# Query rope path rebuilt in transposed layout: feature-major projection, transposed cos/sin tables, stacking through DRAM, and two schedule edits around it

A Trainium2 kernel in Tile, reviewed for correctness before it was run.

## The reference

~~~python
import jax, jax.numpy as jnp
from jax import lax
import numpy as np
D_MODEL = 2048
BATCH = 1
SEQ = 512
DEPTH = 2
MEM_TOKENS = 256
EPS = 1e-6
ROPE_THETA = 10000.0
Q_BLOCK = 128
MLA_HEADS = D_MODEL // 256
QK_NOPE_DIM = 128
QK_ROPE_DIM = 64
QK_HEAD_DIM = QK_NOPE_DIM + QK_ROPE_DIM
V_HEAD_DIM = 128
Q_LORA_RANK = D_MODEL // 4
KV_LORA_RANK = D_MODEL // 8
MLA_WIDTH = MLA_HEADS * V_HEAD_DIM
CONV_WIDTH = D_MODEL // 4
CONV_K = 3
MEM_HEADS = 4
MEM_HEAD_DIM = D_MODEL // 16
MEM_WIDTH = MEM_HEADS * MEM_HEAD_DIM
MIX_WIDTH = MLA_WIDTH + CONV_WIDTH + MEM_WIDTH
IN_SPLITS = (Q_LORA_RANK, KV_LORA_RANK, QK_ROPE_DIM, CONV_WIDTH, CONV_WIDTH, CONV_WIDTH, MEM_WIDTH, MIX_WIDTH)
IN_COLS = Q_LORA_RANK + KV_LORA_RANK + QK_ROPE_DIM + 3 * CONV_WIDTH + MEM_WIDTH + MIX_WIDTH
kernel_name = "hybrid_mla_shortconv_memory_encoder"
def rmsnorm(x, g):
    x32 = x.astype(jnp.float32)
    y = x32 * lax.rsqrt(jnp.mean(x32 * x32, axis=-1, keepdims=True) + EPS)
    return (y * g.astype(jnp.float32)).astype(x.dtype)
def rope_tables(positions):
    inv_freq = 1.0 / (ROPE_THETA ** (jnp.arange(0, QK_ROPE_DIM, 2, dtype=jnp.float32) / QK_ROPE_DIM))
    ang = positions.astype(jnp.float32)[..., None] * inv_freq
    return jnp.cos(ang), jnp.sin(ang)
def apply_rope(x, cos, sin):
    half = x.shape[-1] // 2
    x32 = x.astype(jnp.float32)
    x1, x2 = x32[..., :half], x32[..., half:]
    return jnp.concatenate([x1 * cos - x2 * sin, x2 * cos + x1 * sin], axis=-1).astype(x.dtype)
def split_cols(z):
    idx = list(np.cumsum(IN_SPLITS)[:-1])
    return jnp.split(z, idx, axis=-1)
def mla_attention(q, k, v):
    b, s, h, dq = q.shape
    nb = s // Q_BLOCK
    scale = QK_HEAD_DIM ** -0.5
    qb = q.reshape(b, nb, Q_BLOCK, h, dq).transpose(1, 0, 2, 3, 4)
    def block(qi):
        sc = jnp.einsum('bqhd,bkhd->bhqk', qi, k).astype(jnp.float32) * scale
        p = jax.nn.softmax(sc, axis=-1).astype(v.dtype)
        return jnp.einsum('bhqk,bkhd->bqhd', p, v)
    o = lax.map(block, qb)
    return o.transpose(1, 0, 2, 3, 4).reshape(b, s, h * V_HEAD_DIM)
def short_gated_conv(gb, gc, xin, w):
    u = gc * xin
    up = jnp.pad(u, ((0, 0), (1, 1), (0, 0)))
    conv = up[:, :-2] * w[0] + up[:, 1:-1] * w[1] + up[:, 2:] * w[2]
    return gb * conv
def memory_attention(q, mem_n, w_mk, w_mv):
    b, m, _ = mem_n.shape
    mk = (mem_n @ w_mk).reshape(b, m, MEM_HEADS, MEM_HEAD_DIM)
    mv = (mem_n @ w_mv).reshape(b, m, MEM_HEADS, MEM_HEAD_DIM)
    sc = jnp.einsum('bshd,bmhd->bhsm', q, mk).astype(jnp.float32) * (MEM_HEAD_DIM ** -0.5)
    p = jax.nn.softmax(sc, axis=-1).astype(mv.dtype)
    o = jnp.einsum('bhsm,bmhd->bshd', p, mv)
    return o.reshape(b, q.shape[1], MEM_WIDTH)
def setup_inputs(seed: int = 0) -> dict:
    key = jax.random.key(seed)
    ks = jax.random.split(key, 16)
    f32 = jnp.float32
    def w(k, shape, fan_in):
        return jax.random.normal(k, shape, f32) * (fan_in ** -0.5)
    def gain(k, shape):
        return 1.0 + 0.02 * jax.random.normal(k, shape, f32)
    x = jax.random.normal(ks[0], (BATCH, SEQ, D_MODEL), f32)
    mem = jax.random.normal(ks[1], (BATCH, MEM_TOKENS, D_MODEL), f32)
    offset = jax.random.randint(ks[2], (BATCH, 1), 0, 4096, dtype=jnp.int32)
    positions = (offset + jnp.arange(SEQ, dtype=jnp.int32)[None, :]).astype(jnp.int32)
    return {
        "x": x,
        "mem": mem,
        "positions": positions,
        "pre_norm_g": gain(ks[3], (DEPTH, D_MODEL)),
        "w_in": w(ks[4], (DEPTH, D_MODEL, IN_COLS), D_MODEL),
        "q_norm_g": gain(ks[5], (DEPTH, Q_LORA_RANK)),
        "w_uq": w(ks[6], (DEPTH, Q_LORA_RANK, MLA_HEADS * QK_HEAD_DIM), Q_LORA_RANK),
        "kv_norm_g": gain(ks[7], (DEPTH, KV_LORA_RANK)),
        "w_ukv": w(ks[8], (DEPTH, KV_LORA_RANK, MLA_HEADS * (QK_NOPE_DIM + V_HEAD_DIM)), KV_LORA_RANK),
        "conv_w": w(ks[9], (DEPTH, CONV_K, CONV_WIDTH), CONV_K),
        "mem_norm_g": gain(ks[10], (DEPTH, D_MODEL)),
        "w_mk": w(ks[11], (DEPTH, D_MODEL, MEM_WIDTH), D_MODEL),
        "w_mv": w(ks[12], (DEPTH, D_MODEL, MEM_WIDTH), D_MODEL),
        "w_o": w(ks[13], (DEPTH, MIX_WIDTH, D_MODEL), MIX_WIDTH),
        "post_norm_g": gain(ks[14], (DEPTH, D_MODEL)),
    }
def reference(x, mem, positions, pre_norm_g, w_in, q_norm_g, w_uq, kv_norm_g, w_ukv, conv_w,
              mem_norm_g, w_mk, w_mv, w_o, post_norm_g):
    b, s, _ = x.shape
    cos, sin = rope_tables(positions)
    for l in range(DEPTH):
        h = rmsnorm(x, pre_norm_g[l])
        z = h @ w_in[l]
        q_lat, kv_lat, k_pe, gb, gc, xin, q_mem, gate = split_cols(z)
        q = (rmsnorm(q_lat, q_norm_g[l]) @ w_uq[l]).reshape(b, s, MLA_HEADS, QK_HEAD_DIM)
        q = jnp.concatenate([q[..., :QK_NOPE_DIM],
                             apply_rope(q[..., QK_NOPE_DIM:], cos[:, :, None, :], sin[:, :, None, :])], axis=-1)
        kv = (rmsnorm(kv_lat, kv_norm_g[l]) @ w_ukv[l]).reshape(b, s, MLA_HEADS, QK_NOPE_DIM + V_HEAD_DIM)
        k_nope, v = kv[..., :QK_NOPE_DIM], kv[..., QK_NOPE_DIM:]
        k_pe = apply_rope(k_pe, cos, sin)
        k = jnp.concatenate([k_nope, jnp.broadcast_to(k_pe[:, :, None, :], (b, s, MLA_HEADS, QK_ROPE_DIM))], axis=-1)
        a_out = mla_attention(q, k, v)
        c_out = short_gated_conv(gb, gc, xin, conv_w[l])
        mem_n = rmsnorm(mem, mem_norm_g[l])
        m_out = memory_attention(q_mem.reshape(b, s, MEM_HEADS, MEM_HEAD_DIM), mem_n, w_mk[l], w_mv[l])
        y = jnp.concatenate([a_out, c_out, m_out], axis=-1) * jax.nn.silu(gate)
        o = y @ w_o[l]
        x = x + rmsnorm(o, post_norm_g[l])
    return x
_drawn_inputs = setup_inputs
def setup_inputs(seed=0):
    import zlib
    import numpy as np
    out = dict(_drawn_inputs(seed))
    spreads = {}
    factors = {'q_norm_g': 8.0, 'kv_norm_g': 8.0, 'mem_norm_g': 8.0}
    for name, (base, spread) in spreads.items():
        noise = np.random.default_rng([zlib.crc32(name.encode()), seed]).standard_normal(out[name].shape)
        drawn = base * np.exp(spread * noise) if base else spread * noise
        out[name] = __import__('jax').numpy.asarray(drawn.astype(out[name].dtype))
    for name, factor in factors.items():
        out[name] = (out[name] * factor).astype(out[name].dtype)
    return out
~~~

## The kernel before

This version passed the check below.

Parts that the change does not touch are left out, as marked.

~~~python
import concourse.bass as bass
import concourse.tile as tile
from concourse import mybir
from concourse.masks import make_identity
F32 = mybir.dt.float32
F32R = mybir.dt.float32r
I32 = mybir.dt.int32
AF = mybir.ActivationFunctionType
ALU = mybir.AluOpType
AX = mybir.AxisListType
P = 128
D = 2048
S = 512
KT = D // P
NT = S // P
MT = 256
HEADS = 8
NOPE = 128
ROPE = 64
HALF = ROPE // 2
QR_ = 512
KVR = 256
EPS = 1e-6
O_Q, O_KV, O_PE = 0, 512, 768
O_GB, O_GC, O_XI, O_QM, O_G = 832, 1344, 1856, 2368, 2880
SC_MLA = 192 ** -0.5
SC_MEM = 128 ** -0.5
INV_FREQ = [
# ... lines 29 to 48 left out
MAGIC = 1.5 * 2.0 ** 23
TWO_PI = 6.283185307179586
PI_DOWN = 3.1415925
RAW, PIECES, SLABS = 8, 4, 19
class Unit:
    def __init__(self, key, loads=(), more=None, plus=None, alloc=None, gain=None, keep=None, other=None):
        self.key = key
        self.loads = loads
# ... lines 57 to 63 left out
class Program:
    def __init__(self, nc, raw, hi, lo, ahead=2, loads_ahead=6, more_ahead=5):
        self.nc = nc
        self.pools = raw, hi, lo
# ... lines 68 to 77 left out
    def begin_prep(self, n):
        return lambda: self.prep(n)
    def add(self, fn, units=(), room=0.0, ahead=None):
        self.steps.append((list(units), fn, room, self.ahead if ahead is None else ahead))
    def defer(self, cost, fn):
# ... lines 83 to 92 left out
    def run(self):
# ... lines 94 to 112 left out
        def load(upto):
            upto = max(upto, self.early)
            while at["load"] < min(upto, len(seq)):
                u = seq[at["load"]]
                if u.loads:
                    t = raw.tile([P, 1024], F32, tag="raw", name=f"wr{len(tiles)}")
# ... lines 119 to 122 left out
                if u.plus is not None:
                    t = raw.tile([P, 1024], F32, tag="raw", name=f"wr{len(tiles)}")
# ... lines 125 to 148 left out
        def prep(upto):
            while at["prep"] < min(upto, len(seq)):
# ... lines 151 to 165 left out
                if u.alloc is None:
                    hi = hip.tile([P, 1024], F32R, tag="wh", name=f"wh{c}")
                    lo = lop.tile([P, 1024], F32R, tag="wl", name=f"wl{c}")
# ... lines 169 to 171 left out
                if u.gain is None:
                    nc.scalar.copy(hi[:, :n], src)
                    flush()
                    def rest(c=c, n=n, src=src, hi=hi, lo=lo):
                        nc.vector.tensor_tensor(lo[:, :n], src, hi[:, :n].bitcast(F32), op=ALU.subtract)
                        if c in after and seq[after[c]].more is not None:
# ... lines 178 to 208 left out
def encoder(tc, x, mem, positions, pre_norm_g, w_in, q_norm_g, w_uq, kv_norm_g, w_ukv, conv_w,
# ... lines 210 to 214 left out
    def pool(name, bufs=1, **kw):
        return es.enter_context(tc.tile_pool(name=name, bufs=bufs, **kw))
    const = pool("const", reuse_waits="tile")
    stat = pool("stat", bufs=4, reuse_waits="tile")
    raw_p = pool("raw", bufs=RAW, reuse_waits="tile")
    hi_p = pool("hi", bufs=3, reuse_waits="tile")
    lo_p = pool("lo", bufs=3, reuse_waits="tile")
    piece = pool("piece", bufs=PIECES, reuse_waits="tile")
    slabs = pool("slabs", bufs=SLABS, reuse_waits="tile")
    banks = pool("banks", bufs=8, space=bass.MemoryType.PSUM)
    dram = pool("dram", space=bass.MemoryType.DRAM)
    pr = Program(nc, raw_p, hi_p, lo_p)
    add = pr.add
    G = {}
    n_id = [0]
    def nm(s):
        n_id[0] += 1
        return f"{s}_{n_id[0]}"
    def bank(name="ps", dt=F32):
        return banks.tile([P, 512], dt, tag="bank", name=nm(name))
    def slab(name, dt=F32):
        return slabs.tile([P, D], dt, tag="slab", name=nm(name))
    def scrap(name, w=512, dt=F32):
        return piece.tile([P, 512], dt, tag="piece", name=nm(name))[:, :w]
    def small(w=1, tag="st"):
        return stat.tile([P, w], F32, tag=tag, name=nm(tag))
    def mm3s(items, late=1):
        for turn in ((0, 0), (0, 1) if late == 0 else (1, 0), (1, 0) if late == 0 else (0, 1)):
            for ps, a, b, first, last, kw in items:
                nc.tensor.matmul(ps, a[turn[0]], b[turn[1]], start=first and turn == (0, 0),
                                 stop=last and turn == ((1, 0) if late == 0 else (0, 1)), **kw)
    def split_to(hi, lo, src):
        nc.scalar.copy(hi, src)
        nc.vector.tensor_tensor(lo, src, hi.bitcast(F32), op=ALU.subtract)
# ... lines 249 to 256 left out
    def setup():
        ident = scrap("ident", P)
        make_identity(nc, ident)
        identr = const.tile([P, P], F32R, name="identr")
        nc.vector.tensor_copy(identr, ident)
        mhalf = const.tile([P, 4], F32, name="mhalf")
        nc.gpsimd.memset(mhalf, -0.5)
        G.update(ident=identr.bitcast(F32), identr=identr, mhalf=mhalf, junk=const.tile([P, 512], mybir.dt.bfloat16, name="junk"))
# ... lines 265 to 273 left out
    def turn_constants():
# ... lines 275 to 280 left out
        cols = const.tile([P, m], F32, name="cols")
# ... lines 282 to 288 left out
    def positions_load():
        pi = G["posi"] = const.tile([P, NT], I32, name="posi")
        with nc.allow_non_contiguous_dma("positions"):
            nc.sync.dma_start(pi, positions.rearrange("o (t p) -> p (o t)", p=P))
        G["inv"] = const.tile([P, HALF], F32, name="inv")
        row(G["inv"], inv_freq)
    def tables():
        n = NT * HALF
        v = {}
        def begin():
            v["scr"] = slab("ropescr").rearrange("p (i n) -> p i n", n=n)
            pf = const.tile([P, NT], F32, name="posf")
# ... lines 301 to 317 left out
        def wave(shift):
            def g():
                q, f, tot, c = (v["scr"][:, i, :] for i in (2, 3, 4, 5))
                name = "cos2" if shift else "sin2"
                dst = G[name] = const.tile([P, NT, 2, HALF], F32, name=name)
# ... lines 323 to 346 left out
    LEFT = {"P1": "A11", "P2": "A12", "P3": "S4", "P4": "A22", "P5": "S1", "P6": "S2", "P7": "S3"}
# ... lines 348 to 381 left out
    FIRST = [["P1"], ["P2"], ["P5"], ["P6"], ["P3", "P7"], ["P4"]]
    HEAD = [["P1"], ["P2"], ["P5"], ["P6"], ["P3", "P7"], ["P4"]]
    STEADY = [["P1"], ["P5", "P2"], ["P6"], ["P3", "P7"], ["P4"]]
    SECOND = [["P2"], ["P1"], ["P5"], ["P6"], ["P3", "P7"], ["P4"]]
    FOUR = [["P2"], ["P1"], ["P3", "P5", "P6", "P7"], ["P4"]]
    def group(left, key, w, block, slot, passes, final, hold=None, by_two=False):
        bk = {}
        apart = passes is HEAD or passes is FIRST
        def unit(q, c):
            def of(name, *loads, more=None, plus=None, alloc=None, **kw):
                return Unit((key, name, c), [block(h, j, c) for h, j in loads],
                            None if more is None else block(*more, c), None if plus is None else block(*plus, c), alloc,
# ... lines 394 to 444 left out
        def banks_for(q):
# ... lines 446 to 449 left out
            else:
                bk[q] = [bank(q), bank(q)]
        def products(q, c, tt, ops):
            hi, lo = (a.rearrange("p (j c) -> p j c", j=2) for a in ops)
            pr.until(lambda: left.there(LEFT[q], 2 * c, tt))
# ... lines 455 to 459 left out
        def step(q, c):
# ... lines 461 to 470 left out
            return f
        def two(q, c):
            def f(*ops):
                banks_for(q)
# ... lines 475 to 563 left out
    def projection(l):
# ... lines 565 to 569 left out
        C = {}
# ... lines 571 to 596 left out
        L = G["left"]
# ... lines 598 to 611 left out
    def mem_rows():
        for t in range(2):
            hs = slab("mhs")
            normalise_rows(G.pop(f"mraw{t}"), hs)
            G[f"mhs{t}"] = hs
    def mem_turn(q):
        if q % 4 == 0:
            G.setdefault("mT", []).append((slab("mH", F32R), slab("mL", F32R)))
        ps = bank("mps")
        for j in range(2):
            for t in range(2):
                kt = 2 * q + j
                nc.tensor.transpose(ps[:, (2 * j + t) * P:(2 * j + t + 1) * P],
                                    G[f"mhs{t}"][:, kt * P:(kt + 1) * P], G["ident"])
        sl = slice((q % 4) * 512, (q % 4 + 1) * 512)
        split_to(G["mT"][-1][0][:, sl], G["mT"][-1][1][:, sl], ps)
        if q % 4 == 3 and depth > 1:
            for i in range(2):
                nc.gpsimd.dma_start(G["mTd"][2 * (q // 4) + i], G["mT"][-1][i].bitcast(F32))
    def mem_reload(i):
        t = slab(("mH", "mL")[i % 2], F32R)
        nc.gpsimd.dma_start(t, G["mTd"][i])
        if i % 2 == 0:
            G["mT half"] = t
        else:
            G.setdefault("mT", []).append((G.pop("mT half"), t))
    def mem_kt(kt, sl=slice(None)):
        return tuple(t.rearrange("p (k c) -> p k c", c=256)[:, kt % 8, sl] for t in G["mT"][kt // 8])
    def mem_steps(l):
        def unit(name, w, kp):
            return Unit((name, l, kp), [w[kp * 256:(kp + 1) * 256, :].rearrange("(a p) c -> p a c", p=P)],
                        gain=lambda: [G[f"gm_{l}"][:, 2 * kp + a:2 * kp + a + 1] for a in range(2)])
        def keys(kp):
            def f(wk):
                if kp == 0:
                    two = [bank("mk") for _ in range(2)]
                    G["mk"] = [two[i // 2][:, (i % 2) * MT:(i % 2 + 1) * MT] for i in range(4)]
                    G["mv"] = [bank("mv") for _ in range(2)]
                kh, kl = (a.rearrange("p (j c) -> p j c", j=2) for a in wk)
                mm3s([(G["mk"][i], (kh[:, j, i * P:(i + 1) * P], kl[:, j, i * P:(i + 1) * P]), mem_kt(2 * kp + j),
                       kp == 0 and j == 0 and i % 2 == 0, kp == 7 and j == 1, {"skip_group_check": True})
                      for i in range(4) for j in range(2)], 0 if kp else 1)
                if kp == 7:
                    km = G["Km"] = slab("Km", F32R).rearrange("p (s i c) -> p s i c", s=2, i=4)
                    for i in range(4):
                        split_to(km[:, 0, i, :], km[:, 1, i, :], G["mk"][i])
            return f
        def values(kp):
            def f(wv):
                vh, vl = (a.rearrange("p (j c) -> p j c", j=2) for a in wv)
                mm3s([(G["mv"][t], mem_kt(2 * kp + j, slice(t * P, (t + 1) * P)), (vh[:, j, :], vl[:, j, :]),
                       kp == 0 and j == 0, kp == 7 and j == 1, {}) for t in range(2) for j in range(2)])
                if kp < 7:
                    return
                vm = G["Vm"] = slab("Vm", F32R).rearrange("p (s t c) -> p s t c", s=2, t=2)
                for t in range(2):
                    split_to(vm[:, 0, t, :], vm[:, 1, t, :], G["mv"][t])
                G.pop("mT")
                if l > 0:
                    for n in ("Km", "Vm"):
                        d = G[n + "d"] = dram.tile([P, D], F32, name=f"{n}d{l}")
                        nc.gpsimd.dma_start(d, G.pop(n).rearrange("p a b c -> p (a b c)").bitcast(F32))
            return f
        return [s for kp in range(8) for s in ((keys(kp), [unit("mk", w_mk[l], kp)], 0.8),
                                               (values(kp), [unit("mv", w_mv[l], kp)], 0.8))]
    def mem_fetch():
        for n, k in (("Km", 4), ("Vm", 2)):
            t = slab(n, F32R)
            nc.gpsimd.dma_start(t, G[n + "d"])
            G[n] = t.rearrange("p (s i c) -> p s i c", s=2, i=k)
    def turn4(view, j, dst=None):
        ps = bank("tps")
        for t in range(NT):
            nc.tensor.transpose(ps[:, t * P:(t + 1) * P], view(t)[:, j * P:(j + 1) * P], G["ident"])
        return ps
    def y_slab(k):
        if k not in G["ys"]:
            G["ys"][k] = slab("y").rearrange("p (j c) -> p j c", j=4)
        return G["ys"][k]
    def gate_turn(j, view, c):
# ... lines 692 to 695 left out
    def conv_turn(l, c, C):
        def f():
            u = turn4(lambda t: C["gc"][:, t, :], c)
            y, w = y_slab(2)[:, c, :], G[f"cw{l}"]
            nc.vector.tensor_scalar_mul(y, u, w[:, 1, c:c + 1])
            nc.vector.scalar_tensor_tensor(y[:, 1:], u[:, :S - 1], w[:, 0, c:c + 1], y[:, 1:], op0=ALU.mult, op1=ALU.add)
            nc.vector.scalar_tensor_tensor(y[:, :S - 1], u[:, 1:], w[:, 2, c:c + 1], y[:, :S - 1],
                                           op0=ALU.mult, op1=ALU.add)
            g = turn4(lambda t: C["gb"][:, t, :], c)
            nc.vector.tensor_tensor(y, y, g, op=ALU.mult)
        return f
    def qm_turn(j, C):
        def f():
            if j == 0:
                G["Qm"] = tuple(slab(n, F32R).rearrange("p (i c) -> p i c", i=4) for n in ("QmH", "QmL"))
            ps = turn4(lambda t: C["qm"][:, t, :], j)
            hi, lo = G["Qm"][0][:, j, :], G["Qm"][1][:, j, :]
            nc.scalar.activation(hi, ps, AF.Copy, scale=SC_MEM)
            nc.vector.scalar_tensor_tensor(lo, ps, SC_MEM, hi.bitcast(F32), op0=ALU.mult, op1=ALU.subtract)
        return f
    def normalise(views, n, by=None):
        junk = scrap("junk", n)
        ssq = small(NT, "ssq4")
        for t, v in enumerate(views):
            nc.scalar.activation(junk, v, AF.Square, accum_out=ssq[:, t:t + 1])
        r = rsqrt_mean(ssq, n, NT)
        if by:
            nc.gpsimd.tensor_scalar(r, r, by, None, op0=ALU.mult)
        for t, v in enumerate(views):
            nc.vector.tensor_scalar_mul(v, v, r[:, t:t + 1])
    def latents_begin(l, C):
# ... lines 727 to 730 left out
    def k_rope(C):
        m = scrap("kpm").rearrange("p (b t s i) -> p b t s i", b=2, t=NT, s=2)
        m1, m2 = m[:, 0], m[:, 1]
        for t in range(NT):
            kp = C["lat"][t][:, O_PE:O_PE + ROPE].rearrange("p (s i) -> p s i", s=2)
            nc.vector.tensor_tensor(m1[:, t], kp, G["cos2"][:, t], op=ALU.mult)
            for s in range(2):
                nc.vector.tensor_tensor(m2[:, t, s, :], kp[:, 1 - s, :], G["sin2"][:, t, s, :], op=ALU.mult)
        nc.vector.tensor_tensor(m1, m1, m2, op=ALU.add)
        kr = m1.rearrange("p t s i -> p t (s i)")
        krA = scrap("krA", dt=F32R).rearrange("p (t d i) -> p t d i", t=NT, d=2)
        krB = scrap("krB", dt=F32R).rearrange("p (t d i) -> p t d i", t=NT, d=2)
        for d in range(2):
            nc.scalar.copy(krA[:, :, d, :], kr)
            nc.vector.tensor_tensor(krB[:, :, d, :], kr, krA[:, :, d, :].bitcast(F32), op=ALU.subtract)
        G["kr"] = krA, krB
    def k_rope_turn():
        kab = slab("KAB", F32R)
        for n, src in enumerate(G["kr"]):
            ps = bank("krps", F32R)
            for t in range(NT):
                nc.tensor.transpose(ps[:, t * P:(t + 1) * P], src[:, t].rearrange("p d i -> p (d i)"), G["identr"])
            nc.scalar.copy(kab[:, n * S:(n + 1) * S], ps.bitcast(F32))
        G["KA"], G["KB"] = kab[:, :S], kab[:, S:2 * S]
    def latent_turn(l, tag, j):
        def f():
            if j == 0:
                if tag == "cq":
                    G["cq"] = tuple(slab(n, F32R).rearrange("p (k c) -> p k c", c=S) for n in ("cqH", "cqL"))
                else:
                    both = slab("ckv", F32R).rearrange("p (s k c) -> p s k c", s=2, k=2)
                    G["ckv"] = both[:, 0], both[:, 1]
            views = G["q" if tag == "cq" else "kv"]
            ps = turn4(lambda t: views[t], j)
            H, L = G[tag]
            g = G[f"{tag}{l}"][:, j:j + 1]
            nc.scalar.activation(H[:, j, :], ps, AF.Copy, scale=g)
            nc.vector.scalar_tensor_tensor(L[:, j, :], ps, g, H[:, j, :].bitcast(F32), op0=ALU.mult, op1=ALU.subtract)
        return f
    def q_rope_steps(l):
        wl = w_uq[l].rearrange("(a p) (h c) -> p a h c", p=P, c=NOPE + ROPE)
        st = {}
        def keep():
            if "w" not in st:
                st["w"] = slab("qrH", F32R), slab("qrL", F32R)
                return tuple(t[:, :1024] for t in st["w"])
            return tuple(t[:, 1024:] for t in st["w"])
        units = [Unit(("qr", l, kp), [wl[:, 2 * kp + a, :, NOPE:] for a in range(2)], alloc=keep) for kp in range(2)]
        def products(t):
            def f(*ch):
                cH, cL = G["cq"]
                hi, lo = (a.rearrange("p (j c) -> p j c", j=4) for a in st["w"])
                ps = st["ps", t] = bank("qr")
                sl = slice(t * P, (t + 1) * P)
                mm3s([(ps, (cH[:, k, sl], cL[:, k, sl]), (hi[:, k, :], lo[:, k, :]), k == 0, k == 3, {})
                      for k in range(4)])
            return f
        def rotate(t, sc):
            q8 = st.pop(("ps", t)).rearrange("p (h s i) -> p h s i", h=HEADS, s=2)
            m1 = sc[:, :512].rearrange("p (h s i) -> p h s i", h=HEADS, s=2)
            m2 = sc[:, 512:].rearrange("p (h s i) -> p h s i", h=HEADS, s=2)
            cos, sin = G["cos2"][:, t], G["sin2"][:, t]
            for s in range(2):
                nc.vector.tensor_tensor(m1[:, :, s, :], q8[:, :, s, :],
                                        cos[:, s:s + 1, :].broadcast_to([P, HEADS, HALF]), op=ALU.mult)
                nc.vector.tensor_tensor(m2[:, :, s, :], q8[:, :, 1 - s, :],
                                        sin[:, s:s + 1, :].broadcast_to([P, HEADS, HALF]), op=ALU.mult)
            nc.vector.tensor_tensor(m1, m1, m2, op=ALU.add)
            return m1.rearrange("p h s i -> p h (s i)")
        def rot(t):
            def g():
                mr = rotate(t, raw_p.tile([P, 1024], F32, tag="raw", name=nm("rm")))
                qs = st["qs", t] = raw_p.tile([P, 1024], F32R, tag="raw", name=nm("qs")).rearrange(
                    "p (h s i) -> p h s i", h=HEADS, s=2)
                split_to(qs[:, :, 0, :], qs[:, :, 1, :], mr)
            return g
        def turn(t):
            def g():
                if t == 0:
                    G["QR"] = [slab("QR", F32R).rearrange("p (h c) -> p h c", c=S) for _ in range(2)]
                qs = st.pop(("qs", t))
                for g4 in range(2):
                    pt = bank("qrt", F32R)
                    for h in range(4):
                        nc.tensor.transpose(pt[:, h * P:(h + 1) * P], qs[:, 4 * g4 + h].rearrange("p s i -> p (s i)"),
                                            G["identr"])
                    nc.scalar.copy(G["QR"][g4][:, :, t * P:(t + 1) * P],
                                   pt.bitcast(F32).rearrange("p (h c) -> p h c", h=4))
            return g
        return [[(products(t), units if t == 0 else []), (rot(t), [])] for t in range(NT)], [(turn(t), []) for t in range(NT)]
    def qkv_steps(l, pair, st):
        wl = w_uq[l].rearrange("(a p) (h c) -> p a h c", p=P, c=NOPE + ROPE)
        qu = Unit(("uq", l, pair), [wl[:, :, 2 * pair + i, :NOPE] for i in range(2)])
        ku = Unit(("ukv", l, pair), [w_ukv[l].rearrange("(a p) c -> p a c", p=P)[:, :, pair * 512:(pair + 1) * 512]])
        def two(name):
            return slab(name, F32R).rearrange("p (s i c) -> p s i c", s=2, i=2)
        def fq(i):
            def g(*ch):
                if ch:
                    st["qw"] = ch[0]
                    st["Q"] = two("Q")
                hi, lo = (a[:, i * 512:(i + 1) * 512].rearrange("p (j c) -> p j c", j=4) for a in st["qw"])
                cH, cL = G["cq"]
                ps = bank("qps")
                mm3s([(ps, (hi[:, j, :], lo[:, j, :]), (cH[:, j, :], cL[:, j, :]), j == 0, j == 3, {})
                      for j in range(4)], 0)
                split_to(st["Q"][:, 0, i, :], st["Q"][:, 1, i, :], ps)
            return g
        def fk(i):
            def g(*ch):
                if ch:
                    st["kw"] = tuple(a.rearrange("p (j c) -> p j c", j=2) for a in ch[0])
                    st["K"] = two("K")
                hi, lo = st["kw"]
                cH, cL = G["ckv"]
                ps = bank("kps")
                mm3s([(ps, (hi[:, j, i * 256:i * 256 + P], lo[:, j, i * 256:i * 256 + P]),
                       (cH[:, j, :], cL[:, j, :]), j == 0, j == 1, {}) for j in range(2)], 0)
                split_to(st["K"][:, 0, i, :], st["K"][:, 1, i, :], ps)
            return g
        def fv(b):
            def g():
                if b == 0:
                    st["V"] = slab("V", F32R).rearrange("p (s k c) -> p s k c", s=2, k=NT)
                hi, lo = (a.rearrange("p j (h c) -> p j h c", h=2)[:, :, :, NOPE:] for a in st["kw"])
                cH, cL = G["ckv"]
                ps = bank("vps")
                for i in range(2):
                    sl = slice((2 * b + i) * P, (2 * b + i + 1) * P)
                    mm3s([(ps[:, i * 256:(i + 1) * 256].rearrange("p (h c) -> p h c", h=2),
                           (cH[:, j, sl], cL[:, j, sl]), (hi[:, j], lo[:, j]), j == 0, j == 1, {}) for j in range(2)])
                p3 = ps.rearrange("p (i c) -> p i c", i=2)
                split_to(st["V"][:, 0, 2 * b:2 * b + 2, :], st["V"][:, 1, 2 * b:2 * b + 2, :], p3)
            return g
        return [(fq(0), [qu]), (fq(1), []), (fk(0), [ku]), (fk(1), []), (fv(0), []), (fv(1), [])]
    def head_iters(j, rope, src, keys):
        kts = keys // P
        st = {}
        def score(t):
            def g():
                QH, QL, KH, KL = src()[0]
                sl = slice(t * P, (t + 1) * P)
                ps = bank("sc")[:, :keys]
                nc.tensor.matmul(ps, QH[:, sl], KH, start=True, stop=False)
                nc.tensor.matmul(ps, QL[:, sl], KH, start=False, stop=False)
                if rope is not None:
                    q = G["QR"][rope // 4][:, rope % 4, sl]
                    nc.tensor.matmul(ps, q, G["KA"], start=False, stop=False)
                    nc.tensor.matmul(ps, q, G["KB"], start=False, stop=False)
                nc.tensor.matmul(ps, QH[:, sl], KL, start=False, stop=True)
                nmax = small(1, "nm")
                nc.vector.tensor_reduce(nmax, ps, axis=AX.X, op=ALU.max, negate=True)
                pt = scrap("P", keys)
                tot = small(1, "tot")
                nc.scalar.activation(pt, ps, AF.Exp, bias=nmax, accum_out=tot)
                rec = small(1, "rec")
                nc.vector.reciprocal(rec, tot)
                nc.scalar.activation(pt, pt, AF.Copy, scale=rec)
                st[t] = pt
            return g
        def trans(t):
            def g():
                if t % 2 == 0:
                    st["PT"] = slab("PT", F32R).rearrange("p (s k c) -> p s k c", s=2, k=4)
                pt = st.pop(t)
                ps = bank("ptp")[:, :keys]
                for k in range(kts):
                    nc.tensor.transpose(ps[:, k * P:(k + 1) * P], pt[:, k * P:(k + 1) * P], G["ident"])
                sl = slice((t % 2) * P, (t % 2 + 1) * P)
                split_to(st["PT"][:, 0, :kts, sl], st["PT"][:, 1, :kts, sl], ps.rearrange("p (k c) -> p k c", k=kts))
                st["PT", t // 2] = st["PT"]
            return g
        def av(b):
            def g():
                if b == 0:
                    st["o"] = bank("o")
                VH, VL = src()[1]
                PT = st.pop(("PT", b))
                mm3s([(st["o"][:, b * 256:(b + 1) * 256], (VH(k), VL(k)), (PT[:, 0, k, :], PT[:, 1, k, :]),
                       k == 0, k == kts - 1, {}) for k in range(kts)])
                if b == 1:
                    y = G["ys"][j // 4][:, j % 4, :]
                    nc.vector.tensor_tensor(y, st["o"], y, op=ALU.mult)
            return g
        return [((score(t), [], 0.4), trans(t), av(t // 2) if t % 2 else None) for t in range(NT)]
    def mla_head(h, st):
        i = h % 2
        def src():
            Q, K, V = st["Q"], st["K"], st["V"]
            ds = slice(i * P, (i + 1) * P)
            return (Q[:, 0, i], Q[:, 1, i], K[:, 0, i], K[:, 1, i]), (lambda k: V[:, 0, k, ds], lambda k: V[:, 1, k, ds])
        return head_iters(h, h, src, S)
    def mem_head(i):
        def src():
            Q, K, V = G["Qm"], G["Km"], G["Vm"]
            ds = slice(i * P, (i + 1) * P)
            return ((Q[0][:, i], Q[1][:, i], K[:, 0, i], K[:, 1, i]),
                    (lambda k: V[:, 0, k, ds], lambda k: V[:, 1, k, ds]))
        return head_iters(12 + i, None, src, MT)
    def pipeline(its, between):
        n = len(its)
        for k in range(max(n + 6, max(between) + 1)):
            if k < n:
                add(*its[k][0])
            for s in between.get(k, ()):
                add(*s)
            if 0 <= k - 3 < n:
                add(its[k - 3][1])
            if 0 <= k - 5 < n and its[k - 5][2]:
                add(its[k - 5][2])
    def spread(n, steps, start=0.0):
        out = {}
        for k, s in enumerate(steps):
            out.setdefault(int(n * start + k * n * (1 - start) / len(steps)), []).append(s)
        return out
    def mixer(l, C, gates, pair2, tail):
        rope, turns = q_rope_steps(l)
        if l == 0:
            ms = [(f, u, 1.0) for f, u, _ in mem_steps(l)]
            add(tables)
            add(lambda: pr.defer(3.5, lambda: k_rope(C)))
            for q in range(8):
                add(lambda q=q: mem_turn(q))
                add(gates[q])
                if q:
                    put(ms[2 * q - 2:2 * q - 1])
                if q == 5:
                    add(pr.settle)
                    add(k_rope_turn)
                if q > 5:
                    put(rope[q - 6], turns[q - 7:q - 6])
                if q:
                    put(ms[2 * q - 1:2 * q])
            put(rope[2], turns[1:2], ms[14:15], rope[3], turns[2:3], ms[15:])
        else:
            add(mem_fetch)
            for t in range(NT):
                put([(g, []) for g in gates[2 * t:2 * t + 2]], rope[t])
            put(turns[:1])
        sts = [{} for _ in range(4)]
        qkv = qkv_steps(l, 0, sts[0])
        its = [it for i in range(4) for it in mem_head(i)]
        m = len(its)
        between = spread(m, qkv)
        for k, s in enumerate(turns[3:] if l == 0 else turns[1:]):
            between[k] = between.get(k, []) + [s]
        for pair in range(4):
            for i in range(2):
                its += mla_head(2 * pair + i, sts[pair])
            nxt = tail if pair == 3 else spread(6 if pair == 2 else 8, qkv_steps(l, pair + 1, sts[pair + 1]))
            if pair == 2:
                nxt.update(pair2)
            for k, v in nxt.items():
                between[m + 8 * pair + k] = v
        pipeline(its, between)
    def y_blocks(p):
        ys = G["ys"]
        a, b = ys[p], ys[2 + p]
        return a[:, :, :256], b[:, :, :256], a[:, :, 256:], b[:, :, 256:]
    def out_proj(l):
        last = l == depth - 1
        st = {"n": [0] * NT, "og": {}, "ssq": {}}
        def og(t):
            if t not in st["og"]:
                st["og"][t] = slab("og")
                st["ssq"][t] = small(5, f"ssqo{t}")
                nc.gpsimd.memset(st["ssq"][t][:, 4:], EPS)
            return st["og"][t]
        def gains(g):
            def f():
                for j in range(2):
                    st["g", g, j] = scrap("g2")
                    nc.gpsimd.dma_start(st["g", g, j], post_norm_g[l, (2 * g + j) * 512:(2 * g + j + 1) * 512]
                                        .partition_broadcast(P))
            return f
        def block(g):
# ... lines 1007 to 1013 left out
        def fin(g):
            def f(i, j, tt):
                t, k = 2 * i + tt, 2 * g + j
                cs = slice(k * 512, (k + 1) * 512)
                def scale():
                    o = st["og"][t][:, cs]
                    nc.scalar.activation(G["junk"], o, AF.Square, scale=D ** -0.5, accum_out=st["ssq"][t][:, k:k + 1])
                    if last and t == NT - 1 and k == 2:
                        st["o2"] = scrap("o2")
                        nc.vector.tensor_tensor(st["o2"], o, st["g", g, j], op=ALU.mult)
                    else:
                        nc.vector.tensor_tensor(o, o, st["g", g, j], op=ALU.mult)
                    st["n"][t] += 1
                    if st["n"][t] == 4:
                        residual(l, st, t)
                pr.defer(0.7, scale)
            return f
        def fetch(t):
            def f():
                if last and t < 1:
                    st["pre"] = nc.sync.dma_start(out[0][:P, :], G["src"][:P, :])
                    return
                st.setdefault("x", {})[t] = slab("xr")
                nc.sync.dma_start(st["x"][t], G["src"][t * P:(t + 1) * P, :])
            return f
        hold_n = [0]
        def hold():
            if hold_n[0] % 2 == 0:
                st["hold"] = slab("T4h", F32R), slab("T4l", F32R)
            k = hold_n[0] % 2
            hold_n[0] += 1
# ... lines 1045 to 1048 left out
    def residual(l, st, t):
        last = l == depth - 1
        rows = slice(t * P, (t + 1) * P)
        og = st["og"][t]
        tot = small(1, "tot2")
        nc.vector.tensor_reduce(tot, st["ssq"][t], axis=AX.X, op=ALU.add)
        r = st["r", t] = small(1, "r2")
        nc.gpsimd.tensor_tensor(r, tot, G["mhalf"][:, :1], op=ALU.pow)
        def part(c, n=1024):
            cs = slice(c, c + n)
            if last and t < 1:
                nc.scalar.activation(og[:, cs], og[:, cs], AF.Copy, scale=st["r", t])
                added = nc.gpsimd.dma_start(out[0][rows, cs], og[:, cs], accum_op=ALU.add)
                tc.add_manual_dep(added.ins, st["pre"].ins.name, mybir.DependencyInfo(
                    mybir.DependencyClass.Sync, mybir.DependencyReason.DATA), reason="the residual is there")
                return
            xt = st["x"][t]
            o = st["o2"] if n == 512 and c == 1024 else og[:, cs]
            nc.vector.scalar_tensor_tensor(xt[:, cs], o, st["r", t], xt[:, cs], op0=ALU.mult, op1=ALU.add)
            if last:
                nc.sync.dma_start(out[0][rows, cs], xt[:, cs])
            else:
                nc.gpsimd.dma_start(G["dst"][rows, cs], xt[:, cs])
        def ready():
            G[f"xo{t}"] = st["x"].pop(t), og
        cost = 0.3 if last and t < 1 else 1.2
        pr.defer(cost, lambda: part(0))
        if "o2" in st and t == NT - 1:
            pr.defer(0.7, lambda: part(1536, 512))
            pr.defer(0.7, lambda: part(1024, 512))
# ... lines 1079 to 1088 left out
    def next_rows(t):
        def f():
            xt, og = G.pop(f"xo{t}")
            nc.scalar.activation(og, xt, AF.Copy, scale=G[f"xr{t}"])
            G[f"hs{t}"] = og
        return f
    def warm(n):
        ps = bank("warm")
        for k in range(n):
            nc.tensor.transpose(ps[:, (k % 4) * P:(k % 4 + 1) * P], G["ident"], G["ident"])
    def put(*passes):
        for steps in passes:
            for s in steps:
                add(*s)
    def weave(steps, extra, every):
        out, extra = [], list(extra)
        for k, s in enumerate(steps):
            out.append(s)
            if (k + 1) % every == 0 and extra:
                out.append(extra.pop(0))
        return out + extra
    written = ExitStack()
# ... lines 1111 to 1136 left out
    for l in range(depth):
# ... lines 1138 to 1219 left out
        if l == 0:
            add(mem_load)
            G["mTd"] = dram.tile([4, P, D], F32, name="mTd")
# ... lines 1223 to 1246 left out
        def route(l=l):
            if l == depth - 1:
                G["src"], G["dst"] = G["dst"], out[0]
            else:
                G["src"], G["dst"] = x[0], dram.tile([S, D], F32, name="xs")
# ... lines 1252 to 1274 left out
_INS = ["x", "mem", "positions", "pre_norm_g", "w_in", "q_norm_g", "w_uq", "kv_norm_g", "w_ukv", "conv_w",
        "mem_norm_g", "w_mk", "w_mv", "w_o", "post_norm_g"]
def kernel(**inputs):
# ... lines 1278 to 1284 left out
    for name, a in named:
        arrays[f"in_{name}_dram"] = a
        args.append(nc.dram_tensor(f"in_{name}_dram", a.shape, mybir.dt.from_np(a.dtype), kind="ExternalInput").ap())
    args.append(nc.dram_tensor("out_0_dram", (1, S, D), F32, kind="ExternalOutput").ap())
# ... lines 1289 to 1293 left out
~~~

## The change

The rope part of the queries is now projected with features on partitions and tokens on the free axis, so the rotation runs on full 512-wide rows and the per-token-tile TensorE transposes disappear. The rope weights are loaded split by half. The cos/sin tables are transposed once in layer 0 and kept in DRAM for layer 1. The hi and lo parts of the rotated halves are stacked into the `QR` slabs by DMAs through DRAM. Half of the memory heads' softmax scaling moves to VectorE, and a dummy `Exp` loads the table early.

~~~diff
--- before.py
+++ after.py
@@ -774,51 +774,66 @@
             if "w" not in st:
                 st["w"] = slab("qrH", F32R), slab("qrL", F32R)
                 return tuple(t[:, :1024] for t in st["w"])
             return tuple(t[:, 1024:] for t in st["w"])
-        units = [Unit(("qr", l, kp), [wl[:, 2 * kp + a, :, NOPE:] for a in range(2)], alloc=keep) for kp in range(2)]
-        def products(t):
+        units = [Unit(("qr", l, kp), [wl[:, 2 * kp + a, :, NOPE + x * HALF:NOPE + (x + 1) * HALF] for a in range(2) for x in range(2)],
+                      alloc=keep) for kp in range(2)]
+        def products(g, x):
             def f(*ch):
                 cH, cL = G["cq"]
-                hi, lo = (a.rearrange("p (j c) -> p j c", j=4) for a in st["w"])
-                ps = st["ps", t] = bank("qr")
-                sl = slice(t * P, (t + 1) * P)
-                mm3s([(ps, (cH[:, k, sl], cL[:, k, sl]), (hi[:, k, :], lo[:, k, :]), k == 0, k == 3, {})
-                      for k in range(4)])
-            return f
-        def rotate(t, sc):
-            q8 = st.pop(("ps", t)).rearrange("p (h s i) -> p h s i", h=HEADS, s=2)
-            m1 = sc[:, :512].rearrange("p (h s i) -> p h s i", h=HEADS, s=2)
-            m2 = sc[:, 512:].rearrange("p (h s i) -> p h s i", h=HEADS, s=2)
-            cos, sin = G["cos2"][:, t], G["sin2"][:, t]
-            for s in range(2):
-                nc.vector.tensor_tensor(m1[:, :, s, :], q8[:, :, s, :],
-                                        cos[:, s:s + 1, :].broadcast_to([P, HEADS, HALF]), op=ALU.mult)
-                nc.vector.tensor_tensor(m2[:, :, s, :], q8[:, :, 1 - s, :],
-                                        sin[:, s:s + 1, :].broadcast_to([P, HEADS, HALF]), op=ALU.mult)
-            nc.vector.tensor_tensor(m1, m1, m2, op=ALU.add)
-            return m1.rearrange("p h s i -> p h (s i)")
-        def rot(t):
-            def g():
-                mr = rotate(t, raw_p.tile([P, 1024], F32, tag="raw", name=nm("rm")))
-                qs = st["qs", t] = raw_p.tile([P, 1024], F32R, tag="raw", name=nm("qs")).rearrange(
-                    "p (h s i) -> p h s i", h=HEADS, s=2)
-                split_to(qs[:, :, 0, :], qs[:, :, 1, :], mr)
-            return g
-        def turn(t):
-            def g():
-                if t == 0:
-                    G["QR"] = [slab("QR", F32R).rearrange("p (h c) -> p h c", c=S) for _ in range(2)]
-                qs = st.pop(("qs", t))
-                for g4 in range(2):
-                    pt = bank("qrt", F32R)
-                    for h in range(4):
-                        nc.tensor.transpose(pt[:, h * P:(h + 1) * P], qs[:, 4 * g4 + h].rearrange("p s i -> p (s i)"),
-                                            G["identr"])
-                    nc.scalar.copy(G["QR"][g4][:, :, t * P:(t + 1) * P],
-                                   pt.bitcast(F32).rearrange("p (h c) -> p h c", h=4))
-            return g
-        return [[(products(t), units if t == 0 else []), (rot(t), [])] for t in range(NT)], [(turn(t), []) for t in range(NT)]
+                hi, lo = (a.rearrange("p (k x g m) -> p k x g m", k=4, x=2, g=2)[:, :, x, g, :] for a in st["w"])
+                ps = st["ps", g, x] = bank("qr")
+                mm3s([(ps, (hi[:, k], lo[:, k]), (cH[:, k, :], cL[:, k, :]), k == 0, k == 3, {}) for k in range(4)], 0)
+            return f
+        def rot(g):
+            def f():
+                one, two = st.pop(("ps", g, 0)), st.pop(("ps", g, 1))
+                cos, sin = st["tab"]
+                st["qs", g] = []
+                for a, b, op in ((one, two, ALU.subtract), (two, one, ALU.add)):
+                    m = raw_p.tile([P, 1024], F32, tag="raw", name=nm("rm"))
+                    nc.vector.tensor_tensor(m[:, :S], a, cos, op=ALU.mult)
+                    nc.vector.tensor_tensor(m[:, S:], b, sin, op=ALU.mult)
+                    nc.vector.tensor_tensor(m[:, :S], m[:, :S], m[:, S:], op=op)
+                    qs = raw_p.tile([P, 1024], F32R, tag="raw", name=nm("qs"))
+                    split_to(qs[:, :S], qs[:, S:], m[:, :S])
+                    st["qs", g].append(qs)
+                if g:
+                    nc.scalar.activation(small(1, "nm"), m[:, :1], AF.Exp, scale=0.0)
+            return f
+        def stack(g):
+            def f():
+                qr = slab("QR", F32R)
+                G.setdefault("QR", []).append(qr.rearrange("p (h c) -> p h c", c=S))
+                for x, qs in enumerate(st.pop(("qs", g))):
+                    d = dram.tile([P, 1024], F32, name=nm("qsd"))
+                    nc.gpsimd.dma_start(d, qs.bitcast(F32))
+                    for s in range(2):
+                        r = s * ROPE + x * HALF
+                        nc.gpsimd.dma_start(qr[r:r + HALF, :].rearrange("p (h c) -> p h c", c=S),
+                                            d[:, s * S:(s + 1) * S].rearrange("(h i) c -> i h c", i=HALF))
+            return f
+        def tables_here():
+            tab = raw_p.tile([P, 1024], F32, tag="raw", name=nm("tab"))
+            st["tab"] = tab[:, :S], tab[:, S:]
+            if l:
+                nc.sync.dma_start(tab, G["tabd"])
+                return
+            four = [scrap(n) for n in ("cos4", "sin4")]
+            for v, src in zip(four, (G["cos2"], G["sin2"])):
+                for t in range(NT):
+                    nc.gpsimd.tensor_copy(v[:, t * P:(t + 1) * P].rearrange("p (h i) -> p h i", h=4),
+                                          src[:, t, 1:, :].broadcast_to([P, 4, HALF]))
+            for v, src in zip(st["tab"], four):
+                ps = bank("tab")
+                for t in range(NT):
+                    nc.tensor.transpose(ps[:, t * P:(t + 1) * P], src[:, t * P:(t + 1) * P], G["ident"])
+                nc.scalar.copy(v, ps)
+            G["tabd"] = dram.tile([P, 1024], F32, name="tabd")
+            nc.gpsimd.dma_start(G["tabd"], tab)
+        G.pop("QR", None)
+        return ([[(products(g, x), units if g + x == 0 else [])] + ([(rot(g), [])] if x else []) for g in range(2)
+                 for x in range(2)], [(stack(g), []) for g in range(2)], (tables_here, []))
     def qkv_steps(l, pair, st):
         wl = w_uq[l].rearrange("(a p) (h c) -> p a h c", p=P, c=NOPE + ROPE)
         qu = Unit(("uq", l, pair), [wl[:, :, 2 * pair + i, :NOPE] for i in range(2)])
         ku = Unit(("ukv", l, pair), [w_ukv[l].rearrange("(a p) c -> p a c", p=P)[:, :, pair * 512:(pair + 1) * 512]])
@@ -884,9 +899,12 @@
                 tot = small(1, "tot")
                 nc.scalar.activation(pt, ps, AF.Exp, bias=nmax, accum_out=tot)
                 rec = small(1, "rec")
                 nc.vector.reciprocal(rec, tot)
-                nc.scalar.activation(pt, pt, AF.Copy, scale=rec)
+                if rope is None and t % 2:
+                    nc.vector.tensor_scalar_mul(pt, pt, rec)
+                else:
+                    nc.scalar.activation(pt, pt, AF.Copy, scale=rec)
                 st[t] = pt
             return g
         def trans(t):
             def g():
@@ -943,9 +961,9 @@
         for k, s in enumerate(steps):
             out.setdefault(int(n * start + k * n * (1 - start) / len(steps)), []).append(s)
         return out
     def mixer(l, C, gates, pair2, tail):
-        rope, turns = q_rope_steps(l)
+        rope, stacks, here = q_rope_steps(l)
         if l == 0:
             ms = [(f, u, 1.0) for f, u, _ in mem_steps(l)]
             add(tables)
             add(lambda: pr.defer(3.5, lambda: k_rope(C)))
@@ -956,25 +974,25 @@
                     put(ms[2 * q - 2:2 * q - 1])
                 if q == 5:
                     add(pr.settle)
                     add(k_rope_turn)
+                    add(*here)
                 if q > 5:
-                    put(rope[q - 6], turns[q - 7:q - 6])
+                    put(rope[q - 6])
                 if q:
                     put(ms[2 * q - 1:2 * q])
-            put(rope[2], turns[1:2], ms[14:15], rope[3], turns[2:3], ms[15:])
+            put(rope[2], stacks[:1], ms[14:15], rope[3], ms[15:], stacks[1:])
         else:
             add(mem_fetch)
+            add(*here)
             for t in range(NT):
-                put([(g, []) for g in gates[2 * t:2 * t + 2]], rope[t])
-            put(turns[:1])
+                put([(g, []) for g in gates[2 * t:2 * t + 2]], rope[t], stacks[:1] if t == 2 else [])
+            put(stacks[1:])
         sts = [{} for _ in range(4)]
         qkv = qkv_steps(l, 0, sts[0])
         its = [it for i in range(4) for it in mem_head(i)]
         m = len(its)
         between = spread(m, qkv)
-        for k, s in enumerate(turns[3:] if l == 0 else turns[1:]):
-            between[k] = between.get(k, []) + [s]
         for pair in range(4):
             for i in range(2):
                 its += mla_head(2 * pair + i, sts[pair])
             nxt = tail if pair == 3 else spread(6 if pair == 2 else 8, qkv_steps(l, pair + 1, sts[pair + 1]))
~~~

## The check

The check is the build for the chip, then a run in the instruction-level simulator with its race detector on. The run must end, and the outputs must be finite and agree with the reference within bounds. The ways it can end:

A. it passes
B. a data race: two accesses to the same memory (SBUF, PSUM or DRAM) that nothing orders, a PSUM bank conflict among them
C. a semaphore race: a wait that different increments can meet, or an increment or clear that is not ordered with a wait and can change what the wait sees
D. deadlock or hang: instructions wait on each other for ever, whether the build finds the cycle, the simulator stops, or the run times out
E. NaN or inf turns up in an output or on the way
F. wrong values: finite, but they differ from the reference by more than the check allows
G. a read of memory that was never written or still holds another tile's data, or an access out of bounds
H. the build refuses the kernel: no space, an operand or instruction that the hardware rules do not allow, or a check of the builder such as low-precision accumulation
I. the chip stops the program with an error

## The review, before the run

**Weights and products: safe.** Each unit carries four loads of 8×32 = 256 columns, 1024 in all, in order (a, x, h, i). Two units fill 2048 columns. `"p (k x g m) -> p k x g m"` gives m = 128 = 4 heads × 32. `mm3s(..., 0)` starts on k = 0 at turn (0,0) and stops on k = 3 at turn (1,0), as `fq` does.

**Rotation: safe.** The old code needs `sin2[:, t, 0]` = −sin and `sin2[:, t, 1]` = +sin, and `src[:, t, 1:, :]` takes the positive one. The pairs `(one, two, subtract)` and `(two, one, add)` match `apply_rope`. Each VectorE product has one PSUM input.

**Tables: safe.** `pr.settle` and `k_rope_turn` precede `here`, so `cos2` and `sin2` should exist. Two pieces of four are used. Token order t·128+p agrees with `cq`.

**Stacking layout: safe.** `r = s * ROPE + x * HALF` gives partition order (hi/lo, half, i), which matches the duplicated `KA`/`KB`. The F32 to F32R load goes through GpSimd. The Trainium skill's page "DMA: Bandwidth & Descriptors" allows a casting DMA only there, and `mem_reload` already does the same. Tile tracks the DRAM tiles `qsd` and `tabd`.

**PSUM banks: safe.** `mk` and `mv` hold four and the rope pair two, leaving two for the turns.

**Raw slots: tight.** `tab`, two `qs` and one `m` make four of eight. About four loaded but unprepared weight tiles fill the rest. Their preparation does not depend on `rot`, so this waits rather than locks.

**Softmax edit and dummy `Exp`: safe.** `tensor_scalar_mul(pt, pt, rec)` is the same product. The `Exp` result tile is never read.

**Least trusted: the lifetime of `G["QR"]`.** The old `turn(0)` assigned `G["QR"] = [...]` while the step ran, so each layer replaced the list. Now `stack` does `G.setdefault("QR", []).append(...)` while steps run. The reset `G.pop("QR", None)` stands in the body of `q_rope_steps`, which `mixer` calls while steps are only being collected by `add`.

`def route(l=l)` binds `l` and switches `G["src"]`/`G["dst"]` as a step. That makes sense only if both layers are queued before one `pr.run()`. Both pops then find nothing. Layer 0 appends two slabs and layer 1 appends two more, giving a list of four. `G["QR"][rope // 4]` indexes 0 and 1, so layer 1's scores use layer 0's rotated queries. Layer 1's own slabs are written and never read.

That is wrong arithmetic, but it is also a lifetime change. A tile is released after all its accessors, so layer 0's two `QR` slabs stay occupied through layer 0's `out_proj` and layer 1's projection, until layer 1's heads.

Slab count against `SLABS = 19`:
- `LEFT` names seven operands: A11, A12, A22 and S1 to S4. Each is 8 k-tiles × 256 tokens in hi and lo, two slabs' worth, so 14 slabs. They are used by every column group.
- Building layer 1's operands also needs the four `hs` rows (`G[f"hs{t}"] = og`), each a full slab read for all 16 k-tiles. 14 + 4 = 18 fits in 19.
- With two retained `QR` slabs the need is 20.

The rows cannot be released early. Their 64 transposed blocks would fill 16 banks and only 8 exist, so evacuation into the operand slabs is required. The last operand slab waits for an `hs` or `QR` slot. The `QR` slots wait for layer 1's heads, which wait for that projection.

Layer 0's `out_proj` is similarly tight: 14 operands plus four `og` is 18, against 17 available. The build should find this cycle. If the omitted operand code is more frugal, or releases slabs earlier, the build completes and the result is F.

Chances: A 6%, B 1%, C 1%, D 60%, E 1%, F 26%, G 3%, H 2%, I 0%.

Forecast: D

## The result

The version deadlocked.

~~~text
DeadlockException: Deadlock detected!
Tile y_744_8766 (needed by I-8767, InstTensorScalarPtr from kernel.py::700) is waiting for a slot of tag 'slab' of pool 'slabs' (bufs=19); all of that tag's slots are held by A110_664_7023, A111_678_7183, A120_669_7099, A121_681_7255, A220_690_7406, A221_708_7644, QR_219_3988, QR_230_4089, S10_695_7486, S11_713_7710, S20_703_7557, S21_714_7754, S30_707_7623, S31_718_7818, S40_704_7599, S41_715_7780, gb_709_7686, gc_699_7516, gm_735_8643.
Tile tps_746_8810 (needed by I-8811, InstMatmult from kernel.py::685) is waiting for a slot of tag 'bank' of pool 'banks' (bufs=8); all of that tag's slots are held by P1_737_8651, P1_738_8652, P2_741_8747, P2_742_8748, P5_739_8729, P5_740_8730, tps_743_8761, tps_745_8770.
Tile wh305_8846 (needed by I-8848, InstTensorCopy from kernel.py::173) is waiting for a slot of tag 'wh' of pool 'hi' (bufs=3); all of that tag's slots are held by wh302_8777, wh303_8794, wh304_8827.
Tile wr245_8897 (needed by I-8898, InstDMACopy from kernel.py::111) is waiting for a slot of tag 'raw' of pool 'raw' (bufs=8); all of that tag's slots are held by wr230_8482, wr231_8500, wr232_8519, wr233_8543, wr241_8703, wr242_8824, wr243_8844, wr244_8876.
If the tiles on a line above must be live at the same time, raise bufs= for their tag or give some of them another tag.
  line 1307, in kernel: with tile.TileContext(nc) as tc:
~~~

## The repair

A later version passed the same check. Against the failing version:

~~~diff
--- before.py
+++ after.py
@@ -797,19 +797,20 @@
                     qs = raw_p.tile([P, 1024], F32R, tag="raw", name=nm("qs"))
                     split_to(qs[:, :S], qs[:, S:], m[:, :S])
                     st["qs", g].append(qs)
                 if g:
                     nc.scalar.activation(small(1, "nm"), m[:, :1], AF.Exp, scale=0.0)
             return f
         def stack(g):
             def f():
                 qr = slab("QR", F32R)
-                G.setdefault("QR", []).append(qr.rearrange("p (h c) -> p h c", c=S))
+                G["QR"] = G["QR"][:g] if g else []
+                G["QR"].append(qr.rearrange("p (h c) -> p h c", c=S))
                 for x, qs in enumerate(st.pop(("qs", g))):
                     d = dram.tile([P, 1024], F32, name=nm("qsd"))
                     nc.gpsimd.dma_start(d, qs.bitcast(F32))
                     for s in range(2):
                         r = s * ROPE + x * HALF
                         nc.gpsimd.dma_start(qr[r:r + HALF, :].rearrange("p (h c) -> p h c", c=S),
                                             d[:, s * S:(s + 1) * S].rearrange("(h i) c -> i h c", i=HALF))
             return f
         def tables_here():
@@ -824,19 +825,18 @@
                     nc.gpsimd.tensor_copy(v[:, t * P:(t + 1) * P].rearrange("p (h i) -> p h i", h=4),
                                           src[:, t, 1:, :].broadcast_to([P, 4, HALF]))
             for v, src in zip(st["tab"], four):
                 ps = bank("tab")
                 for t in range(NT):
                     nc.tensor.transpose(ps[:, t * P:(t + 1) * P], src[:, t * P:(t + 1) * P], G["ident"])
                 nc.scalar.copy(v, ps)
             G["tabd"] = dram.tile([P, 1024], F32, name="tabd")
             nc.gpsimd.dma_start(G["tabd"], tab)
-        G.pop("QR", None)
         return ([[(products(g, x), units if g + x == 0 else [])] + ([(rot(g), [])] if x else []) for g in range(2)
                  for x in range(2)], [(stack(g), []) for g in range(2)], (tables_here, []))
     def qkv_steps(l, pair, st):
         wl = w_uq[l].rearrange("(a p) (h c) -> p a h c", p=P, c=NOPE + ROPE)
         qu = Unit(("uq", l, pair), [wl[:, :, 2 * pair + i, :NOPE] for i in range(2)])
         ku = Unit(("ukv", l, pair), [w_ukv[l].rearrange("(a p) c -> p a c", p=P)[:, :, pair * 512:(pair + 1) * 512]])
         def two(name):
             return slab(name, F32R).rearrange("p (s i c) -> p s i c", s=2, i=2)
         def fq(i):
~~~

## Which parts matter

Each of these was run through the same check:

- only the part of the repair at lines 806 to 806 (from `G.setdefault("QR", []).append(qr.rearrange("p (h c) -> p h c", c=S))`) of the failing version: passed the check
- only the part of the repair at lines 833 to 833 (from `G.pop("QR", None)`) of the failing version: deadlocked, as before

## Why

**The fault.** `G["QR"]` is no longer replaced when a layer starts to fill it. `stack` does `G.setdefault("QR", []).append(...)` when its step runs. The only reset, `G.pop("QR", None)`, stands in the body of `q_rope_steps`, which runs while `mixer` is still queueing steps with `add`.

The pop in layer 1's call therefore cleared nothing: had it come after layer 0's `stack` steps, layer 1 would have started an empty list. Layer 0 appends two slabs and layer 1 appends two more. The layer-1 MLA scores read `G["QR"][rope // 4]`, index 0 or 1, which are layer 0's slabs.

A tile's slot is released only after all its accessors. Those late reads keep layer 0's two slabs occupied until layer 1's heads.

**Code order.** `nm` numbers names in the order in which steps create them:
- `QR_219` and `QR_230`: layer 0's stacks.
- The projection operands: up to `S31_718`, with `gc_699` and `gb_709` among them.
- `gm_735`, then the P1, P5 and P2 banks.
- `tps_743`, `y_744` and `tps_745`: one `conv_turn`.
- Later: layer 1's Q, K, V and QR slabs and the scores.

The QR slabs precede these operands, so this projection is layer 1's.

**The arithmetic.** `LEFT` names seven operands of two slabs each, 14 in all. With two QR slabs and gb, gc and gm, that is 19 of `SLABS = 19`. `y_slab(2)` in `conv_turn` asks for the twentieth.

The instruction numbers fit that function. `tps_743_8761` is followed by four transposes, then the tile `y_744_8766`. I-8767 is the `tensor_scalar_mul` at line 700, and two more VectorE operations reach `tps_745_8770`.

**The cycle.** `y` waits for a slab. The two QR slabs are released by layer 1's scores, which come later in code. Those scores need Q and K slabs, and slabs of one tag are first written in code order, so they queue behind `y`.

The other holders do not drain either. `tps_743` is read by the stopped multiply, and `tps_745` by the later `tensor_tensor(y, y, g, op=ALU.mult)`. With six banks in P1, P2 and P5, `tps_746` gets none. The `wh` and `raw` waits stand further on in the same jam.

**The repair.** Line 806 becomes `G["QR"] = G["QR"][:g] if g else []` followed by an append. Layer 1's `stack(0)` now rebinds the name as the step runs, so its scores read their own slabs. Layer 0's slabs lose those readers and are free before layer 1's projection. By the same count, 17 slabs would be held at the failing point and `y` would make 18.

The runs of parts decide. Line 806 alone passed. Removing the pop at line 833 alone deadlocked as before. The pop is dead code, neither cause nor cure.

This is a cure. A larger `SLABS` might get past the wait, but layer 1 would still use layer 0's rotated queries; that is not run. The weight layout, rotation, tables, DRAM stacking, VectorE scaling and dummy `Exp` all stay in the version that passed.

**Not settled.** Most of the code of `group` and `projection` is left out. Which queued instruction keeps the operands, `gm` and the three `wh` tiles from being released is therefore not shown, nor is which step asked for `tps_746`.

## On a chip

The deadlock itself never reaches a chip, because the `DeadlockException` is raised at `with tile.TileContext(nc) as tc:` and no program comes out. By the code, a build with enough slabs would take the rope term of layer 1's MLA scores from layer 0's rotated queries, on a chip as in the simulator; this is not run.

## The review in hindsight

The review was right in letter and cause. The deciding step was to set `G.setdefault("QR", []).append(...)`, which acts when a step runs, against `G.pop("QR", None)`, which acts while steps are collected. It then read the stale index as a longer slab lifetime as well as wrong arithmetic.

Its real flaw is the place. It argued "The rows cannot be released early" and "The last operand slab waits for an `hs` or `QR` slot". The message shows all 14 operands in place beside both QR slabs, with no `hs` slab among the holders, so that stage was passed.

It also called layer 0's `out_proj` tight at "18, against 17 available". That would have stopped the build earlier, yet the tool stopped in layer 1's projection. In both sums it took four full rows to be live beside all 14 operands, which the lines shown do not establish.

The twentieth slab was the `y` of `conv_turn`. The call `y_slab(2)` and the reads of `C["gc"]` and `C["gb"]` were visible, but the slab count left them out. When `conv_turn` is queued and where `gc` and `gb` get their slabs lie in left-out lines.

## What to carry to other kernels

Where steps are queued first and run later, a reset that has to take effect between those steps must itself run as a step. A reset in the function that builds the steps acts before any of them has filled the state. When a per-layer assignment becomes an append, check which layer's tile each index reads. A stale reference in Tile is a lifetime as well as a value: every late read holds the slot, so recount the pool with the retained tiles included. Do not answer such a deadlock with more slots before asking why the old tiles are still held.
